# Reordered instruction streams for the mixing start, the third norm with its three-part split, and the first expert job's set-up

A Trainium2 kernel in raw Bass, reviewed for correctness before it was run.

## The reference

~~~python
import math
import jax, jax.numpy as jnp
from jax import lax
import numpy as np
D_MODEL = 1024
BATCH = 1
SEQ = 256
DEPTH = 1
MEM_LEN = 256
D_CONV = 512
CONV_HEADS = 8
D_SSM = 512
SSM_GROUP = 16
SSM_GROUPS = D_SSM // SSM_GROUP
SSM_STATE = 64
CONV_WIDTH = 3
D_IN_PROJ = 3 * D_CONV + D_SSM
D_MIX = D_CONV + D_SSM
XATTN_HEADS = 4
XATTN_HEAD_DIM = D_MODEL // XATTN_HEADS
N_EXPERTS = 32
TOP_K = 4
D_EXPERT = D_MODEL
SWIGLU_LIMIT = 7.0
SWIGLU_ALPHA = 1.702
EXPERT_BLOCK = 256
NORM_EPS = 1e-5
kernel_name = "hybrid_conv_s5_xattn_moe"
def _rmsnorm(x, g):
    xf = x.astype(jnp.float32)
    y = xf * lax.rsqrt(jnp.mean(xf * xf, axis=-1, keepdims=True) + NORM_EPS)
    return (y * g.astype(jnp.float32)).astype(x.dtype)
def _conv_mixer(bg, cg, xc, conv_w):
    v = cg * xc
    conv = lax.conv_general_dilated(
        v, conv_w[:, None, :].astype(v.dtype), window_strides=(1,),
        padding=[(CONV_WIDTH - 1, 0)],
        dimension_numbers=("NWC", "WIO", "NWC"),
        feature_group_count=D_CONV)
    return bg * conv
def _cplx_scan_op(e1, e2):
    a1r, a1i, b1r, b1i = e1
    a2r, a2i, b2r, b2i = e2
    ar = a1r * a2r - a1i * a2i
    ai = a1r * a2i + a1i * a2r
    br = a2r * b1r - a2i * b1i + b2r
    bi = a2r * b1i + a2i * b1r + b2i
    return ar, ai, br, bi
def _ssm_mixer(u, a_re, a_im, log_dt, b_re, b_im, c_re, c_im, d, w_glu):
    bsz, seq, _ = u.shape
    f32 = jnp.float32
    uf = u.astype(f32)
    ug = uf.reshape(bsz, seq, SSM_GROUPS, SSM_GROUP)
    a_re = a_re.astype(f32); a_im = a_im.astype(f32)
    b_re = b_re.astype(f32); b_im = b_im.astype(f32)
    dt = jnp.exp(log_dt.astype(f32))[:, None]
    mag = jnp.exp(dt * a_re)
    abar_re = mag * jnp.cos(dt * a_im)
    abar_im = mag * jnp.sin(dt * a_im)
    den = a_re * a_re + a_im * a_im
    p_re = abar_re - 1.0
    p_im = abar_im
    q_re = (p_re * a_re + p_im * a_im) / den
    q_im = (p_im * a_re - p_re * a_im) / den
    bb_re = q_re[..., None] * b_re - q_im[..., None] * b_im
    bb_im = q_re[..., None] * b_im + q_im[..., None] * b_re
    bu_re = jnp.einsum("blgc,gnc->blgn", ug, bb_re)
    bu_im = jnp.einsum("blgc,gnc->blgn", ug, bb_im)
    ar = jnp.broadcast_to(abar_re, bu_re.shape)
    ai = jnp.broadcast_to(abar_im, bu_re.shape)
    _, _, s_re, s_im = lax.associative_scan(_cplx_scan_op, (ar, ai, bu_re, bu_im), axis=1)
    y = (jnp.einsum("blgn,gcn->blgc", s_re, c_re.astype(f32))
         - jnp.einsum("blgn,gcn->blgc", s_im, c_im.astype(f32)))
    y = y.reshape(bsz, seq, D_SSM) + d.astype(f32) * uf
    y = jax.nn.gelu(y)
    y = y * jax.nn.sigmoid(y @ w_glu.astype(f32))
    return y.astype(u.dtype)
def _cross_attn(h, mem_n, w_q, w_kv, w_o):
    bsz, seq, _ = h.shape
    m = mem_n.shape[1]
    q = (h @ w_q).reshape(bsz, seq, XATTN_HEADS, XATTN_HEAD_DIM)
    kv = mem_n @ w_kv
    k = kv[..., :D_MODEL].reshape(bsz, m, XATTN_HEADS, XATTN_HEAD_DIM)
    v = kv[..., D_MODEL:].reshape(bsz, m, XATTN_HEADS, XATTN_HEAD_DIM)
    s = jnp.einsum("blhd,bmhd->bhlm", q, k).astype(jnp.float32) * (XATTN_HEAD_DIM ** -0.5)
    p = jax.nn.softmax(s, axis=-1).astype(h.dtype)
    o = jnp.einsum("bhlm,bmhd->blhd", p, v).reshape(bsz, seq, D_MODEL)
    return o @ w_o
def _moe(h2d, w_router, b_router, w_gu, b_gu, w_down, b_down):
    n_tok = h2d.shape[0]
    logits = (h2d @ w_router + b_router).astype(jnp.float32)
    top_val, top_idx = lax.top_k(logits, TOP_K)
    gates = jax.nn.softmax(top_val, axis=-1)
    n_assign = n_tok * TOP_K
    e_flat = top_idx.reshape(-1)
    tok_flat = jnp.arange(n_assign, dtype=jnp.int32) // TOP_K
    g_flat = gates.reshape(-1)
    order = jnp.argsort(e_flat)
    e_sorted = e_flat[order]
    tok_sorted = tok_flat[order]
    g_sorted = g_flat[order]
    counts = jnp.bincount(e_flat, length=N_EXPERTS)
    starts = jnp.cumsum(counts) - counts
    padded = (counts + EXPERT_BLOCK - 1) // EXPERT_BLOCK * EXPERT_BLOCK
    pends = jnp.cumsum(padded)
    pstarts = pends - padded
    dest = pstarts[e_sorted] + (jnp.arange(n_assign) - starts[e_sorted])
    n_blocks = -(-(n_assign + N_EXPERTS * (EXPERT_BLOCK - 1)) // EXPERT_BLOCK)
    n_rows = n_blocks * EXPERT_BLOCK
    tok_buf = jnp.zeros((n_rows,), jnp.int32).at[dest].set(tok_sorted)
    g_buf = jnp.zeros((n_rows,), h2d.dtype).at[dest].set(g_sorted.astype(h2d.dtype))
    blk_expert = jnp.minimum(
        jnp.searchsorted(pends, jnp.arange(n_blocks) * EXPERT_BLOCK, side="right"),
        N_EXPERTS - 1)
    def run_block(args):
        tok, g, e = args
        xb = h2d[tok]
        gu = xb @ w_gu[e] + b_gu[e]
        x_glu = jnp.minimum(gu[:, :D_EXPERT], SWIGLU_LIMIT)
        x_lin = jnp.clip(gu[:, D_EXPERT:], -SWIGLU_LIMIT, SWIGLU_LIMIT)
        act = x_glu * jax.nn.sigmoid(SWIGLU_ALPHA * x_glu) * (x_lin + 1.0)
        out = act @ w_down[e] + b_down[e]
        return out * g[:, None]
    out_blocks = lax.map(run_block, (tok_buf.reshape(n_blocks, EXPERT_BLOCK),
                                     g_buf.reshape(n_blocks, EXPERT_BLOCK), blk_expert))
    return jnp.zeros_like(h2d).at[tok_buf].add(out_blocks.reshape(n_rows, D_MODEL))
def setup_inputs(seed: int = 0) -> dict:
    key = jax.random.key(seed)
    ks = jax.random.split(key, 32)
    f32 = jnp.float32
    def nrm(k, shape, scale):
        return jax.random.normal(k, shape, f32) * scale
    def gain(k, shape):
        return 1.0 + 0.02 * jax.random.normal(k, shape, f32)
    L, G, N, C = DEPTH, SSM_GROUPS, SSM_STATE, SSM_GROUP
    n_idx = jnp.arange(N, dtype=f32)
    a_re = -0.5 + 0.01 * jax.random.normal(ks[4], (L, G, N), f32)
    a_im = math.pi * n_idx + 0.01 * jax.random.normal(ks[5], (L, G, N), f32)
    log_dt = jax.random.uniform(ks[6], (L, G), f32, math.log(1e-3), math.log(1e-1))
    return {
        "x": nrm(ks[0], (BATCH, SEQ, D_MODEL), 1.0),
        "mem": nrm(ks[1], (BATCH, MEM_LEN, D_MODEL), 1.0),
        "norm_mix": gain(ks[2], (L, D_MODEL)),
        "w_in": nrm(ks[3], (L, D_MODEL, D_IN_PROJ), D_MODEL ** -0.5),
        "conv_w": nrm(ks[7], (L, CONV_WIDTH, D_CONV), CONV_WIDTH ** -0.5),
        "ssm_a_re": a_re,
        "ssm_a_im": a_im,
        "ssm_log_dt": log_dt,
        "ssm_b_re": nrm(ks[8], (L, G, N, C), (2 * C) ** -0.5),
        "ssm_b_im": nrm(ks[9], (L, G, N, C), (2 * C) ** -0.5),
        "ssm_c_re": nrm(ks[10], (L, G, C, N), (2 * N) ** -0.5),
        "ssm_c_im": nrm(ks[11], (L, G, C, N), (2 * N) ** -0.5),
        "ssm_d": nrm(ks[12], (L, D_SSM), 1.0),
        "w_glu": nrm(ks[13], (L, D_SSM, D_SSM), D_SSM ** -0.5),
        "norm_conv_out": gain(ks[14], (L, D_CONV)),
        "norm_ssm_out": gain(ks[15], (L, D_SSM)),
        "w_out": nrm(ks[16], (L, D_MIX, D_MODEL), D_MIX ** -0.5),
        "norm_xattn": gain(ks[17], (L, D_MODEL)),
        "norm_mem": gain(ks[18], (L, D_MODEL)),
        "w_q": nrm(ks[19], (L, D_MODEL, D_MODEL), D_MODEL ** -0.5),
        "w_kv": nrm(ks[20], (L, D_MODEL, 2 * D_MODEL), D_MODEL ** -0.5),
        "w_o": nrm(ks[21], (L, D_MODEL, D_MODEL), D_MODEL ** -0.5),
        "norm_moe": gain(ks[22], (L, D_MODEL)),
        "w_router": nrm(ks[23], (L, D_MODEL, N_EXPERTS), D_MODEL ** -0.5),
        "b_router": nrm(ks[24], (L, N_EXPERTS), 0.01),
        "w_gu": nrm(ks[25], (L, N_EXPERTS, D_MODEL, 2 * D_EXPERT), D_MODEL ** -0.5),
        "b_gu": nrm(ks[26], (L, N_EXPERTS, 2 * D_EXPERT), 0.01),
        "w_down": nrm(ks[27], (L, N_EXPERTS, D_EXPERT, D_MODEL), D_EXPERT ** -0.5),
        "b_down": nrm(ks[28], (L, N_EXPERTS, D_MODEL), 0.01),
        "norm_final": gain(ks[29], (D_MODEL,)),
    }
def reference(x, mem, norm_mix, w_in, conv_w, ssm_a_re, ssm_a_im, ssm_log_dt,
              ssm_b_re, ssm_b_im, ssm_c_re, ssm_c_im, ssm_d, w_glu,
              norm_conv_out, norm_ssm_out, w_out, norm_xattn, norm_mem,
              w_q, w_kv, w_o, norm_moe, w_router, b_router, w_gu, b_gu,
              w_down, b_down, norm_final):
    bsz, seq, _ = x.shape
    for l in range(DEPTH):
        h = _rmsnorm(x, norm_mix[l])
        proj = h @ w_in[l]
        bg = proj[..., :D_CONV]
        cg = proj[..., D_CONV:2 * D_CONV]
        xc = proj[..., 2 * D_CONV:3 * D_CONV]
        u = proj[..., 3 * D_CONV:]
        y_conv = _rmsnorm(_conv_mixer(bg, cg, xc, conv_w[l]), norm_conv_out[l])
        y_ssm = _rmsnorm(_ssm_mixer(u, ssm_a_re[l], ssm_a_im[l], ssm_log_dt[l],
                                    ssm_b_re[l], ssm_b_im[l], ssm_c_re[l], ssm_c_im[l],
                                    ssm_d[l], w_glu[l]), norm_ssm_out[l])
        x = x + jnp.concatenate([y_conv, y_ssm], axis=-1) @ w_out[l]
        h = _rmsnorm(x, norm_xattn[l])
        m = _rmsnorm(mem, norm_mem[l])
        x = x + _cross_attn(h, m, w_q[l], w_kv[l], w_o[l])
        h = _rmsnorm(x, norm_moe[l])
        y = _moe(h.reshape(bsz * seq, D_MODEL), w_router[l], b_router[l],
                 w_gu[l], b_gu[l], w_down[l], b_down[l])
        x = x + y.reshape(bsz, seq, D_MODEL)
    return _rmsnorm(x, norm_final)
_drawn_inputs = setup_inputs
def setup_inputs(seed=0):
    import zlib
    import numpy as np
    out = dict(_drawn_inputs(seed))
    spreads = {}
    factors = {'ssm_a_re': 64.0,
     'norm_conv_out': 3.53,
     'norm_xattn': 6.362,
     'norm_mem': 8.0,
     'b_router': 21.12,
     'b_gu': 64.0,
     'b_down': 64.0,
     'norm_final': 8.609,
     'norm_moe': 8.0}
    for name, (base, spread) in spreads.items():
        noise = np.random.default_rng([zlib.crc32(name.encode()), seed]).standard_normal(out[name].shape)
        drawn = base * np.exp(spread * noise) if base else spread * noise
        out[name] = __import__('jax').numpy.asarray(drawn.astype(out[name].dtype))
    for name, factor in factors.items():
        out[name] = (out[name] * factor).astype(out[name].dtype)
    return out
~~~

## The kernel before

This version passed the check below.

Parts that the change does not touch are left out, as marked.

~~~python
import math
from contextlib import ExitStack
import concourse.bass as bass
from concourse import mybir
F32 = mybir.dt.float32
BF16 = mybir.dt.bfloat16
I32 = mybir.dt.int32
ALU = mybir.AluOpType
ACT = mybir.ActivationFunctionType
AX = mybir.AxisListType
P = 128
D = 1024
SEQ = 256
TT = SEQ // P
KT = D // P
HALF = 512
D_CONV = 512
CT = D_CONV // P
GROUPS, GCH, NST = 32, 16, 64
ST_TILES = GROUPS * NST // P
HEADS, HD = 4, 256
E = 32
C = 64
TOPK = 4
LIMIT, ALPHA = 7.0, 1.702
EPS = 1e-5
MAX_EXTRA = SEQ * TOPK // (C + 1)
PASSES = SEQ // C - 1
JT = E + MAX_EXTRA + 1
PRE_SLOTS = 9
SLOTS = 12
U_CH, CONV_CH, K_CH, V_CH, GLU_CH, WO_CH, WQ_CH, XO_CH = 0, 2, 8, 12, 16, 17, 21, 25
N_PRE = 29
FIFO_JOBS = 6
TILE_JOB = 5
DVE_LOOP_LINKS = 3
# ... lines 37 to 43 left out
def hybrid_layer(nc, x, mem, norm_mix, w_in, conv_w, ssm_a_re, ssm_a_im, ssm_log_dt, ssm_b_re, ssm_b_im,
# ... lines 45 to 47 left out
    with ctx:
        def sb(name, cols, dt=F32, parts=P):
            return ctx.enter_context(nc.sbuf_tensor(name, [parts, cols], dt))
        def sem(name):
            return ctx.enter_context(nc.semaphore(name))
        W = ctx.enter_context(nc.sbuf_tensor("W", [P, SLOTS, 2 * D], F32))
        R1 = sb("R1", 12288)
        XR = sb("XR", TT * D)
        HT = sb("HT", KT * SEQ)
        MT = sb("MT", KT * SEQ)
        KR = sb("KR", KT * SEQ)
        VR = sb("VR", KT * SEQ)
# ... lines 60 to 67 left out
        SCR = W[:, PRE_SLOTS:SLOTS, :].rearrange("p s n -> p (s n)")
# ... lines 69 to 74 left out
        V = VR[:, :].rearrange("p (t n) -> p t n", t=TT)
# ... lines 76 to 82 left out
        BT = R1[:, 8192:12288].rearrange("p (m j r s) -> p m j r s", m=CT, j=4, r=2)
# ... lines 84 to 101 left out
        PR = SCR[0:16, 4224:6144]
# ... lines 103 to 116 left out
        QT = R1[:, 0:2048].rearrange("p (k t) -> p k t", k=KT)
        PA = R1[:, 2048:4096].rearrange("p (h t m) -> p h t m", h=HEADS, t=TT)
        PT = R1[:, 4096:6144].rearrange("p (h m t) -> p h m t", h=HEADS, m=TT)
        OT = R1[:, 6144:8192].rearrange("p (k t) -> p k t", k=KT)
# ... lines 121 to 134 left out
        IN_BIAS, IN_P, IN_PT, IN_OT, IN_HT, IN_XN, IN_RES, IN_K, IN_V = range(SLOTS, SLOTS + 9)
        EB = R1[:, 0:2048]
# ... lines 137 to 178 left out
        bk = [ctx.enter_context(nc.psum_tensor(f"bank{i}", [P, HALF], F32)) for i in range(8)]
# ... lines 180 to 220 left out
        COS_DVE = 4
# ... lines 222 to 233 left out
        FIRST = len(at)
# ... lines 235 to 243 left out
        def _(sp):
# ... lines 245 to 247 left out
            for r0, src in ((0, norm_mix[0]), (8, norm_mem[0]), (16, norm_xattn[0]), (24, norm_moe[0]),
                            (44, norm_conv_out[0]), (48, norm_ssm_out[0]), (52, ssm_d[0])):
                n = src.shape[0] // P
                sp.dma_start(rows[r0:r0 + n, :], src.rearrange("(r c) -> r c", c=P)).then_inc(rows_ld, 16)
            sp.dma_start(rows[32:44, :], conv_w[0].rearrange("w (r c) -> (w r) c", c=P)).then_inc(rows_ld, 16)
            def slot(n):
                return W[:, n % PRE_SLOTS, :]
# ... lines 255 to 285 left out
            free = {IN_BIAS: ((bias_ready, 1),), IN_K: ((sc_ps, HEADS),), IN_P: ((pt_ps, HEADS),),
                    IN_PT: ((o_ps, HEADS),), IN_V: ((o_ps, HEADS),), IN_OT: ((chunk_used, N_PRE),),
                    IN_HT: ((lg_ps, 1),), IN_RES: ((x_seeded, 1), (xn2_ready, 2), (part_hi[0], 1), (part_hi[1], 1)),
                    IN_XN: ((xr3_ready, 2),)}
            for s in scratch_slots:
# ... lines 291 to 311 left out
                with sp.Fori(E, n_jobs) as t:
                    later_job(t, sp.value_load(job_ei[0:1, bass.ds(t, 1)], min_val=0, max_val=E - 1))
            for t in range(TT):
                for h in range(2):
                    sp.wait_ge(fin_ready, 2 * t + h + 1)
                    sp.dma_start(out[0, t * P:(t + 1) * P, h * HALF:(h + 1) * HALF],
                                 out_n[:, t, h * HALF:(h + 1) * HALF]).then_inc(out_done, 16)
            sp.wait_ge(out_done, 16 * TT * 2)
        @block.tensor
        def _(pe):
            mm, tr = nc.tensor.matmul, nc.tensor.transpose
            def chunk(n):
                pe.wait_ge(full[n % PRE_SLOTS], 16 * (n // PRE_SLOTS + 1))
                return W[:, n % PRE_SLOTS, :]
            pe.wait_ge(consts, 2)
            pe.wait_ge(rows_ld, 16 * 8)
            tr(bk[6][:, 0:56], rows, ident[0:56, 0:56]).then_inc(rows_t, 1)
            def transpose_tokens(src, banks, done, ready, base, halves):
                for t in range(TT):
                    for q, b in enumerate(banks):
                        if halves and q % 2 == 0:
                            pe.wait_ge(ready, base + 2 * t + q // 2 + 1)
                        elif not halves and q == 0:
                            pe.wait_ge(ready, base + t + 1)
                        for k in range(2):
                            last = tr(bk[b][:, k * SEQ + t * P:k * SEQ + (t + 1) * P],
                                      src[:, t, (2 * q + k) * P:(2 * q + k + 1) * P], ident[:, :])
                        if t == TT - 1:
                            last.then_inc(done, 1)
            transpose_tokens(xn, (0, 1, 2, 3), xT_ps, xn_ready, 0, False)
            def proj(q, n, act):
                w = chunk(n).rearrange("p (k n) -> p k n", k=KT)
                if q >= 4:
                    pe.wait_ge(proj_used, q - 3)
                for m in range(2):
                    for k in range(KT):
                        if q in (0, K_CH) and m == 0 and k % 2 == 0:
                            pe.wait_ge(xT_ready if q == 0 else mT_ready, k // 2 + 1)
                        last = mm(bk[q % 4][:, m * SEQ:(m + 1) * SEQ], w[:, k, m * P:(m + 1) * P],
                                  act[:, k, :], start=(k == 0), stop=(k == KT - 1))
                last.then_inc(chunk_used, 1)
            proj(0, 0, hT)
            proj(1, 1, hT)
            pe.wait_ge(par_math, 1)
            for i in range(5):
                last = tr(bk[6][:, 64 + 16 * i:80 + 16 * i], par(8 + i), ident[0:16, 0:16])
            last.then_inc(par_ps, 1)
            proj(2, 2, hT)
            pe.wait_ge(cn_ready, 1)
            for r, b in ((0, 7), (1, 6)):
                if r == 1:
                    pe.wait_ge(pT_ready, 1)
                for m in range(CT):
                    last = tr(bk[b][:, m * P:(m + 1) * P], CNn[:, r, m].rearrange("p w n -> p (w n)"), ident[:, :])
                last.then_inc(bct_ps, 1)
            pe.wait_ge(bd_ready, 1)
            for r, b in ((0, 4), (1, 5)):
                for m in range(CT):
                    last = tr(bk[b][:, m * P:(m + 1) * P],
                              BDn[:, r, 4 * m:4 * m + 4].rearrange("p i w c -> p (i w c)"), ident[:, :])
                last.then_inc(bct_ps, 1)
            proj(3, 3, hT)
            proj(4, 4, hT)
            pe.wait_ge(bct_ready, 4)
            transpose_tokens(mem_n, (4, 5, 6, 7), mT_ps, mn_ready, 0, False)
# ... lines 377 to 431 left out
            last.then_inc(ss_ps, 1)
            def out_proj(first_chunk, n_chunks, act, banks, bank_done, act_ready=None, bank_free=None):
                for i in range(n_chunks):
                    w = chunk(first_chunk + i).rearrange("p (k n) -> p k n", k=2)
# ... lines 436 to 501 left out
            for t in range(TT):
                for k in range(KT):
                    if t == 0 and k % 2 == 0:
                        pe.wait_ge(x2T_ready, k // 2 + 1)
                    last = mm(bk[4][:, E * t:E * (t + 1)], hT[:, k, t * P:(t + 1) * P], wr[:, k, :],
                              start=(k == 0), stop=(k == KT - 1))
            last.then_inc(lg_ps, 1)
            for t in range(TT):
                for h in range(2):
                    last = mm(acc[t][h][:, :], ident[:, :], x_res[:, t, h * HALF:(h + 1) * HALF], start=True,
                              stop=True)
            last.then_inc(x_seeded, 1)
# ... lines 514 to 520 left out
            def gather(t):
                pe.wait_ge(sel_ready, t + 1)
                for k in range(KT):
                    for tt in range(TT):
                        for s in range(3):
                            last = mm(pg_g[:, k * C:(k + 1) * C], xr3[:, tt, s, k * P:(k + 1) * P], sel[:, tt, :],
                                      start=(tt + s == 0), stop=(tt == TT - 1 and s == 2))
                last.then_inc(g_ps, 1)
            def selection_t(t):
                pe.wait_ge(hTe_ready, t + 1)
                for tt in range(TT):
                    last = tr(pg_g[:, tt * P:(tt + 1) * P], selG[:, tt].rearrange("p w c -> p (w c)"), ident[:, :])
                last.then_inc(st_ps, 1)
            def biases(t):
                pe.wait_ge(oh_ready, t + 1)
                for h in range(2):
                    for w, b in ((0, pg_glu), (1, pg_lin)):
                        mm(b[C * h:C * (h + 1), :], oh_cur, bias3[:, w * D + h * HALF:w * D + (h + 1) * HALF],
                           start=True, stop=False)
            gather(0)
            pe.wait_ge(gates_ready, 1)
            for t in range(TT):
                last = tr(bk[6][0:E, t * P:(t + 1) * P], gates[:, t, 0:E], ident[:, :])
            last.then_inc(gT_ps, 1)
            selection_t(0)
            pe.wait_ge(bias_ready, 1)
            biases(0)
            def place(t, c):
                if isinstance(t, int):
                    n = t * SLOTS + c
                    pe.wait_ge(full[at[n]], 16 * filling(n))
                else:
                    n = FIFO_JOBS * SLOTS + c
                    pe.wait_ge(full[at[n]], t * 16 + 16 * (filling(n) - FIFO_JOBS))
                return place_of[at[n]]
            def job(t):
                for k in range(KT):
                    wk = place(t, k)
                    for w, b in ((0, pg_glu), (1, pg_lin)):
                        for h in range(2):
                            last = mm(b[C * h:C * (h + 1), :], hTe[:, k, :],
                                      wk[:, w * D + h * HALF:w * D + (h + 1) * HALF],
                                      start=False, stop=(k == KT - 1))
# ... lines 564 to 575 left out
                for c in range(4):
                    last = tr(pg_t[:, c * P:(c + 1) * P], aa[:, c * P:(c + 1) * P], ident[:, :])
                last.then_inc(actT_ps, 1)
                pe.wait_ge(actT_ready, t + 1)
                for c in range(4):
# ... lines 581 to 586 left out
                    last.then_inc(chunk_used, 1)
                selection_t(t + 1)
                biases(t + 1)
                pe.wait_ge(y_ready, t + 1)
# ... lines 591 to 605 left out
        def _(act):
            A = nc.scalar.activation
            ch = Chain(act, actc)
            for t in range(TT):
                act.dma_start(x_res[:, t, :], x[0, t * P:(t + 1) * P, :]).then_inc(x_ld[t], 16)
            def norm_stats(src, junk, ss, sd, done, ready=None):
                for t in range(TT):
                    if isinstance(ready, list):
# ... lines 614 to 616 left out
                    ch.link(A(junk[:, t, :], src[:, t, :], ACT.Square, accum_out=ss[:, t:t + 1]))
                    A(sd[:, t:t + 1], ss[:, t:t + 1], ACT.Sqrt, bias=eps, scale=1.0 / D).then_inc(done, 1)
            def fetch(func):
                ch.link(A(spare, eps, func))
# ... lines 621 to 631 left out
            def evac(q, dst):
                act.wait_ge(chunk_used, q + 1)
                A(dst, bk[q % 4][:, :].rearrange("p (m t) -> p m t", m=2), ACT.Copy).then_inc(proj_used, 1)
            evac(0, uT[:, 0:2, :])
            evac(1, uT[:, 2:4, :])
            Csv = Cs[:, :].rearrange("p (m t) -> p m t", m=2)
            evac(CONV_CH, Csv)
            for r, b in ((0, 7), (1, 6)):
                act.wait_ge(bct_ps, r + 1)
                A(CTv[:, r], bk[b][:, :].rearrange("p (m c) -> p m c", m=CT), ACT.Copy).then_inc(bct_ready, 1)
            act.wait_ge(consts, 3)
            for r, b in ((0, 4), (1, 5)):
                act.wait_ge(bct_ps, 3 + r)
# ... lines 645 to 671 left out
            for t in range(TT):
                for h in range(2):
                    A(V[:, t, h * HALF:(h + 1) * HALF], bk[2 * t + h][:, :], ACT.Copy).then_inc(v_evac, 1)
            act.wait_ge(chunk_used, GLU_CH + 1)
            for i in range(2):
                A(ge[:, 2 * i:2 * i + 2, :], bk[4 + i][:, :].rearrange("p (m t) -> p m t", m=2),
                  ACT.Sigmoid).then_inc(glu_sig, 1)
            act.wait_ge(ys_ready, 1)
            ch.link(A(sq_s, ysT, ACT.Square))
            for c in range(CT):
                last = A(ysT[:, c, :], ysT[:, c, :], ACT.Copy, scale=gT[:, 48 + c:49 + c])
            last.then_inc(ysg_ready, 1)
            fetch(ACT.Sqrt)
            act.wait_ge(ss_ps, 2)
            for g in range(2):
                for t in range(TT):
                    last = A(sd_cs[:, 2 * g + t:2 * g + t + 1], bk[6][:, 8 * g + 2 * t:8 * g + 2 * t + 1], ACT.Sqrt,
                             bias=eps, scale=1.0 / D_CONV)
            last.then_inc(ss_sd, 1)
            norm_stats(x_res, xn2, ssx, sdx, x1_sd, (x1_ready, 6, 2))
            fetch(ACT.Exp)
            def q_out(h):
                act.wait_ge(chunk_used, WQ_CH + h + 1)
                A(QT[:, 2 * h:2 * h + 2, :], bk[4 + h][:, :].rearrange("p (m t) -> p m t", m=2),
                  ACT.Copy).then_inc(qT_ready, 1)
            def exponentials(h):
                act.wait_ge(mx_ready, h + 1)
                for t in range(TT):
                    last = A(PA[:, h, t, :], bk[h][:, t * SEQ:(t + 1) * SEQ], ACT.Exp,
                             bias=nmx[:, 2 * h + t:2 * h + t + 1], scale=r16[:, t:t + 1],
                             accum_out=sm[:, 2 * h + t:2 * h + t + 1])
                last.then_inc(exp_ready, 1)
            def probs_t_out(h):
                act.wait_ge(pt_ps, h + 1)
                A(PT[:, h], bk[4 + h][:, :].rearrange("p (m t) -> p m t", m=TT), ACT.Copy).then_inc(pt_ready, 1)
            q_out(0)
            for h in range(1, HEADS):
                q_out(h)
                exponentials(h - 1)
            probs_t_out(0)
            exponentials(HEADS - 1)
            for h in range(1, HEADS):
                probs_t_out(h)
            fetch(ACT.Sqrt)
            norm_stats(x_res, xn2, ssx, sdx, x2_sd, (x2_ready, 2, 2))
            fetch(ACT.Exp)
            act.wait_ge(rx_ready, 1)
            for t in (1, 0):
                A(xr3[:, t, 0, :], x_res[:, t, :], ACT.Copy, scale=rsx[:, t:t + 1]).then_inc(part_hi[t], 1)
            for s in (1, 2):
                if s == 2:
                    act.wait_ge(lmax_ready, 1)
                    for t in range(TT):
                        last = A(gexp[:, t, :], lg[:, t, :], ACT.Exp, bias=ngm[:, t:t + 1])
                    last.then_inc(gexp_ready, 1)
                for t in range(TT):
                    act.wait_ge(part_sub[t], s)
                    i = A(xr3[:, t, s, :], xn2[:, t, :], ACT.Copy)
                    i.then_inc(part_hi[t] if s < 2 else xr3_ready, 1)
            fetch(ACT.Sigmoid)
            def job(t):
                act.wait_ge(glu_min, t + 1)
                A(sg, g7, ACT.Sigmoid, scale=ALPHA).then_inc(sig_ready, 1)
                act.wait_ge(chunk_used, t * SLOTS + (N_PRE + SLOTS))
                A(ye, pg_t[:, :], ACT.Copy).then_inc(y_ready, 1)
            job(0)
            job(1)
# ... lines 739 to 742 left out
            with act.If(n_jobs > E):
                with act.Fori(E, n_jobs) as t:
                    job(t)
            fetch(ACT.Sqrt)
            for t in range(TT):
                for h, ss in ((0, ssx), (1, ssm)):
                    act.wait_ge(scattered[2 * t + h], n_jobs)
                    A(junk_n[:, t, h * HALF:(h + 1) * HALF], acc[t][h][:, :], ACT.Square,
                      accum_out=ss[:, t:t + 1]).then_inc(fin_sq, 1)
                act.wait_ge(fin_ss, t + 1)
                A(sdx[:, t:t + 1], rsm[:, t:t + 1], ACT.Sqrt, bias=eps, scale=1.0 / D).then_inc(fin_sd, 1)
        @block.vector
        def _(dve):
            v = nc.vector
            TTo, TS, STT, TC = v.tensor_tensor, v.tensor_scalar, v.scalar_tensor_tensor, v.tensor_copy
            ch = Chain(dve, dvec)
            v.memset(eps, EPS)
            v.memset(ones2, 1.0)
            v.memset(BDn, 0.0)
            v.memset(vp[:, :], 0.0).then_inc(dve_consts, 1)
            def normalise(src, dst, sd, rs, sd_done, done):
                for t in range(TT):
                    dve.wait_ge(sd_done, t + 1)
                    ch.link(v.reciprocal(rs[:, t:t + 1], sd[:, t:t + 1]))
                    TS(dst[:, t, :], src[:, t, :], rs[:, t:t + 1], None, ALU.mult).then_inc(done, 1)
            def gained(dst, banks, g0, ps, ready):
                for q, b in enumerate(banks):
                    dve.wait_ge(ps, q + 1)
                    TTo(dst[:, 2 * q:2 * q + 2, :], bk[b][:, :].rearrange("p (k t) -> p k t", k=2),
                        bc_last(gT[:, g0 + 2 * q:g0 + 2 * q + 2], [P, 2, SEQ]), ALU.mult).then_inc(ready, 1)
            dve.wait_ge(dve_consts, 1)
            normalise(x_res, xn, sdx, rsx, x_sd, xn_ready)
            dve.wait_ge(rows_t, 1)
            TC(gT[:, :], bk[6][:, 0:56]).then_inc(gT_ready, 1)
            dve.wait_ge(gT_ready, 1)
            gained(hT, (0, 1, 2, 3), 0, xT_ps, xT_ready)
            dve.wait_ge(dt_ready, 1)
            dtb = bc_last(par(3)[:, 0:2], [16, 2, NST])
            def wn(ap):
                return ap.rearrange("p (w n) -> p w n", w=2)
            TTo(wn(par(4)), wn(par(0)), dtb, ALU.mult)
            ch.link(TTo(wn(par(5)), wn(par(1)), dtb, ALU.mult))
            MAGIC = 1.5 * 2.0 ** 23
            HI = 6.28125
            LO = 2 * math.pi - HI
            PI_DOWN = 3.1415925
            ch.link(TS(par(7), par(5), 1.0 / (2 * math.pi), MAGIC, ALU.mult, ALU.add))
            ch.link(TS(par(7), par(7), MAGIC, None, ALU.subtract))
            ch.link(STT(par(5), par(7), -HI, par(5), ALU.mult, ALU.add))
            ch.link(STT(par(5), par(7), -LO, par(5), ALU.mult, ALU.add))
            ch.link(TS(par(6), par(5), math.pi / 2, None, ALU.add))
            ch.link(TS(par(7), par(6), math.pi, -2 * math.pi, ALU.is_gt, ALU.mult))
            ch.link(TTo(par(6), par(6), par(7), ALU.add))
            TS(par(6), par(6), PI_DOWN, -PI_DOWN, ALU.min, ALU.max)
            TS(par(5), par(5), PI_DOWN, -PI_DOWN, ALU.min, ALU.max).then_inc(arg_ready, 1)
            TTo(par(13), par(0), par(0), ALU.mult)
            ch.link(TTo(par(14), par(1), par(1), ALU.mult))
# ... lines 800 to 802 left out
            ch.link(TTo(par(7), par(8), par(10), ALU.mult))
            ch.link(TS(par(4), par(4), 1.0, None, ALU.subtract))
            TTo(par(11), par(4), par(0), ALU.mult)
            TTo(par(12), par(7), par(0), ALU.mult)
# ... lines 807 to 813 left out
            normalise(mem_n, mem_n, sdm, rsm, m_sd, mn_ready)
            dve.wait_ge(consts, 4)
            dve.wait_ge(bc_ld, 64)
            for r in range(2):
# ... lines 818 to 835 left out
            v.memset(cosT[:, :, 0:1], 1.0)
            TC(cosT[:, :, 1:2], bc_last(cos1, [P, ST_TILES, 1])).then_inc(pT_ready, 1)
            L, lv = 1, 0
            dve.wait_ge(pT_ready, 1)
# ... lines 840 to 916 left out
            GC = 2.0 * math.sqrt(2.0 / math.pi)
# ... lines 918 to 925 left out
            dve.wait_ge(ss_sd, 1)
            v.reciprocal(r_conv, sd_cs[:, 0:2])
            ch.link(v.reciprocal(r_ssm, sd_cs[:, 2:4]))
            dve.sem_inc(r_ready, 1)
            dve.wait_ge(x2_ld, 16)
            for g, r in ((0, r_conv), (1, r_ssm)):
                for t in range(TT):
                    for h in range(2):
                        b = 2 * t + h
                        dve.wait_ge(*((mix_ps, 3 * g + b + 1) if b < 3 else (chunk_used, WO_CH + 2 * (g + 1))))
                        xs = x_res[:, t, h * HALF:(h + 1) * HALF]
                        if g:
                            dve.wait_ge(x1_ready, 2 * t + h + 1)
                        STT(xs, bk[4 * g + 2 * t + h][:, :], r[:, t:t + 1], xs, ALU.mult, ALU.add).then_inc(x1_ready, 1)
            gained(hT, (0, 1, 2, 3), 16, x1T_ps, x1T_ready)
            dve.wait_ge(x1_sd, 2)
            ch.link(v.reciprocal(rsx, sdx))
            ch.link(TS(r16, rsx, HD ** -0.5, None, ALU.mult))
            def row_max(h):
                dve.wait_ge(sc_ps, h + 1)
                ch.link(v.tensor_reduce(mx[:, 2 * h:2 * h + 2], bk[h][:, :].rearrange("p (t m) -> p t m", t=TT),
                                        AX.X, ALU.max))
                STT(nmx[:, 2 * h:2 * h + 2], mx[:, 2 * h:2 * h + 2], -1.0, r16, ALU.mult, ALU.mult).then_inc(mx_ready, 1)
            def probabilities(h):
                dve.wait_ge(exp_ready, h + 1)
                ch.link(v.reciprocal(rsum[:, 2 * h:2 * h + 2], sm[:, 2 * h:2 * h + 2]))
                for t in range(TT):
                    last = TS(PA[:, h, t, :], PA[:, h, t, :], rsum[:, 2 * h + t:2 * h + t + 1], None, ALU.mult)
                last.then_inc(p_ready, 1)
            for h in range(HEADS):
                row_max(h)
                if h >= 1:
                    probabilities(h - 1)
            probabilities(HEADS - 1)
            for h in range(HEADS):
                dve.wait_ge(o_ps, h + 1)
                TC(OT[:, 2 * h:2 * h + 2, :], bk[h][:, :].rearrange("p (d t) -> p d t", d=2)).then_inc(o_ready, 1)
            for t in range(TT):
                for h in range(2):
                    b = 2 * t + h
                    dve.wait_ge(*((xo_ps, b + 1) if b < 3 else (chunk_used, XO_CH + 4)))
                    xs = x_res[:, t, h * HALF:(h + 1) * HALF]
                    TTo(xs, xs, bk[4 + 2 * t + h][:, :], ALU.add).then_inc(x2_ready, 1)
            dve.wait_ge(consts, 5)
            v.memset(gates, 0.0)
            v.memset(rankm, 0.0)
            gained(hT, (0, 1, 2, 3), 24, x2T_ps, x2T_ready)
            dve.wait_ge(x2_sd, 2)
            v.reciprocal(rsx, sdx).then_inc(rx_ready, 1)
            dve.wait_ge(rx_ready, 1)
            for t in (1, 0):
                TS(xn2[:, t, :], x_res[:, t, :], rsx[:, t:t + 1], None, ALU.mult).then_inc(xn2_ready, 1)
            def rest(s):
                dve.wait_ge(part_hi[0], s + 1)
                TTo(xn2[:, 0, :], xn2[:, 0, :], xr3[:, 0, s, :], ALU.subtract).then_inc(part_sub[0], 1)
            dve.wait_ge(xn2_ready, 2)
            rest(0)
            def select(t, e):
                for tt in range(TT):
                    last = TS(sel[:, tt, :], iota_c, job_b[:, bass.ds(t, 1)], rankm[:, tt, bass.ds(e, 1)],
                              ALU.add, ALU.is_equal)
                return last
            def select_gated(e):
                for tt in range(TT):
                    last = TS(selG[:, tt], sel[:, tt:tt + 1, :].to_broadcast([P, 2, C]), gates[:, tt, bass.ds(e, 1)],
                              None, ALU.mult)
                return last
            def gathered(t):
                dve.wait_ge(g_ps, t + 1)
                TTo(hTe, pg_g[:, :].rearrange("p (k c) -> p k c", k=KT), bc_last(gT[:, 24:32], [P, KT, C]),
                    ALU.mult).then_inc(hTe_ready, 1)
            def back(t):
                dve.wait_ge(st_ps, t + 1)
                for w in range(2):
                    last = TC(STz[C * w:C * (w + 1), w, :], pg_g[C * w:C * (w + 1), 0:SEQ])
                last.then_inc(st_ready, 1)
            dve.wait_ge(wr_ld, 32)
            dve.wait_ge(lg_ps, 1)
            for t in range(TT):
                last = STT(lg[:, t, :], bk[4][:, E * t:E * (t + 1)], rsx[:, t:t + 1], br, ALU.mult, ALU.add)
            ch.link(last)
            for t in range(TT):
                last = v.max(top8[:, t, :], lg[:, t, :])
            ch.link(last)
            TS(ngm, top8[:, :, 0:1].rearrange("p t o -> p (t o)"), -1.0, None, ALU.mult).then_inc(lmax_ready, 1)
            fourth = top8[:, :, TOPK - 1:TOPK].to_broadcast([P, TT, E])
            TTo(gt, lg, fourth, ALU.is_gt)
            ch.link(TTo(eq, lg, fourth, ALU.is_equal))
            for t in range(TT):
                v.tensor_tensor_scan(cum[:, t, :], ones96[:, 0:E], eq[:, t, :], 0.0, ALU.mult, ALU.add)
            ch.link(v.tensor_reduce(need, gt, AX.X, ALU.add))
            ch.link(TS(need, need, -1.0, float(TOPK), ALU.mult, ALU.add))
            for t in range(TT):
                last = STT(cum[:, t, :], cum[:, t, :], need[:, t:t + 1], eq[:, t, :], ALU.is_le, ALU.mult)
            ch.link(last)
            ch.link(TTo(maskf, gt, cum, ALU.add))
            TC(mask16, maskf).then_inc(mask_ready, 1)
            rest(1)
            v.memset(STz, 0.0)
            dve.wait_ge(rank_ps, 1)
            ch.link(STT(rankm[:, :, 0:E], bk[5][:, 0:2 * E].rearrange("p (t e) -> p t e", t=TT), 1.0, maskf,
                        ALU.add, ALU.mult))
            select(0, 0).then_inc(sel_ready, 1)
            TC(oh_cur, onehot[:, 0:1].to_broadcast([96, C])).then_inc(oh_ready, 1)
            dve.wait_ge(gexp_ready, 1)
            ch.link(TTo(gexp, gexp, maskf, ALU.mult))
            ch.link(v.tensor_reduce(gsum, gexp, AX.X, ALU.add))
            ch.link(v.reciprocal(grec, gsum))
            for t in range(TT):
                last = TS(gates[:, t, 0:E], gexp[:, t, :], grec[:, t:t + 1], None, ALU.mult)
            last.then_inc(gates_ready, 1)
            dve.wait_ge(gates_ready, 1)
            dve.wait_ge(sel_ready, 1)
            ch.link(select_gated(0))
            dve.wait_ge(gT_ps, 1)
            TC(gatesT, bk[6][0:E, 0:SEQ]).then_inc(gatesT_ready, 1)
            ch.link(TC(cnt, bk[5][:, 2 * E:3 * E]))
            gathered(0)
            back(0)
            dve.wait_ge(chunk_used, N_PRE + 1)
            ch.link(TC(job_ei[:, 0:E], job_e[:, 0:E]))
            for c in range(PASSES):
                last = TS(flag[:, c * E:(c + 1) * E], cnt, float(C * (c + 1)), None, ALU.is_gt)
            ch.link(last)
            ch.link(v.tensor_tensor_scan(incl, ones96, flag, 0.0, ALU.mult, ALU.add))
            ch.link(TTo(pos, incl, flag, ALU.subtract))
            jf = [P, 8, 96]
            for j in (0, 8):
                ch.link(TTo(eqj, pos.unsqueeze(1).to_broadcast(jf), bc_last(iota_j[:, j:j + 8], jf), ALU.is_equal))
                ch.link(TTo(eqj, eqj, flag.unsqueeze(1).to_broadcast(jf), ALU.mult))
                ch.link(TTo(eqi, eqj, id_b.unsqueeze(1).to_broadcast(jf), ALU.mult))
                ch.link(v.tensor_reduce(job_b[:, E + j:E + j + 8], eqi, AX.X, ALU.add))
                ch.link(TTo(eqi, eqj, id_e.unsqueeze(1).to_broadcast(jf), ALU.mult))
                ch.link(v.tensor_reduce(job_e[:, E + j:E + j + 8], eqi, AX.X, ALU.add))
            TS(n_jobs_i, incl[:, 95:96], float(E), None, ALU.add)
            ch.link(TS(job_ei[:, E:E + 16], job_e[:, E:E + 16], float(E), None, ALU.add))
            dve.sem_inc(jobs_ready, 1)
            dve.wait_ge(jobs_ready, 1)
            lp = Chain(dve, dvel)
            def job(t):
# ... lines 1066 to 1071 left out
                dve.wait_ge(chunk_used, t * SLOTS + (N_PRE + KT))
                TS(g7, pg_glu[:, :], LIMIT, None, ALU.min).then_inc(glu_min, 1)
                lp.link(TS(l7, pg_lin[:, :], LIMIT, -LIMIT, ALU.min, ALU.max))
                dve.wait_ge(glu_min, t + 1)
                lp.link(STT(l7, l7, 1.0, g7, ALU.add, ALU.mult))
                dve.wait_ge(sig_ready, t + 1)
                TTo(aa, l7, sg, ALU.mult).then_inc(act_ready, 1)
                TC(oh_cur, onehot[:, bass.ds(e, 1)].to_broadcast([96, C])).then_inc(oh_ready, 1)
                dve.wait_ge(actT_ps, t + 1)
                TC(actT.rearrange("p (w c) s -> p c w s", w=2),
                   pg_t[:, :].rearrange("p (c w s) -> p c w s", c=4, w=2)).then_inc(actT_ready, 1)
                gathered(t + 1)
# ... lines 1084 to 1095 left out
            for t in range(TT):
                dve.wait_ge(fin_sq, 2 * t + 2)
                TTo(rsm[:, t:t + 1], ssx[:, t:t + 1], ssm[:, t:t + 1], ALU.add).then_inc(fin_ss, 1)
                dve.wait_ge(fin_sd, t + 1)
                ch.link(v.reciprocal(rsx[:, t:t + 1], sdx[:, t:t + 1]))
# ... lines 1101 to 1104 left out
        def _(pool):
# ... lines 1106 to 1109 left out
            g.affine_select(out=ident[:, :], in_=ident[:, :], compare_op=ALU.not_equal, fill=1.0, base=0,
                            pattern=[[-1, P]], channel_multiplier=1).then_inc(consts, 1)
            pool.wait_ge(x_ld[1], 16)
            for r, src in ((0, ssm_b_re), (1, ssm_b_im)):
                pool.dma_start(b_nat[:, r], src[0].rearrange("(i w) n c -> (w n) i c", w=2)).then_inc(bc_ld, 16)
            for r, src in ((0, ssm_c_re), (1, ssm_c_im)):
                pool.dma_start(c_nat[:, r], src[0].rearrange("(m g) c n -> (g c) m n", m=CT)).then_inc(bc_ld, 16)
            g.memset(BT, 0.0).then_inc(consts, 1)
            mrow = tmp_pool[:, 0:32].rearrange("p (a b) -> p a b", a=4)
            ch.link(g.memset(tmp_pool[:, 0:64], 0.0))
# ... lines 1120 to 1181 left out
            pool.wait_ge(y_ps, 4)
            pool.dma_start(x_res, x[0].rearrange("(t p) n -> p t n", p=P)).then_inc(x2_ld, 16)
            pool.wait_ge(bu_ps, ST_TILES)
            for s in range(3):
# ... lines 1186 to 1205 left out
            ch.link(g.memset(onehot, 0.0))
            g.affine_select(out=tri, in_=tri, compare_op=ALU.is_gt, fill=0.0, base=0, pattern=[[1, P]],
                            channel_multiplier=-1)
            for s in range(3):
                ch.link(g.affine_select(out=onehot[:, 0:E], in_=onehot[:, 0:E], compare_op=ALU.not_equal, fill=1.0,
                                        base=-E * s, pattern=[[-1, E]], channel_multiplier=1))
            g.iota(iota_c, [[1, C]], base=1, channel_multiplier=0, allow_small_or_imprecise_dtypes=True)
            g.iota(iota_j, [[1, 16]], base=0, channel_multiplier=0, allow_small_or_imprecise_dtypes=True)
            g.iota(job_e, [[1, JT]], base=0, channel_multiplier=0, allow_small_or_imprecise_dtypes=True)
            g.iota(id_e, [[0, PASSES], [1, E]], base=-E, channel_multiplier=0, allow_small_or_imprecise_dtypes=True)
            ch.link(g.iota(id_b, [[C, PASSES], [0, E]], base=C, channel_multiplier=0,
                           allow_small_or_imprecise_dtypes=True))
            pool.sem_inc(consts, 1)
            for s in range(2):
                if s == 0:
                    pool.wait_ge(xn2_ready, 1)
                pool.wait_ge(part_hi[1], s + 1)
                g.tensor_tensor(xn2[:, 1, :], xn2[:, 1, :], xr3[:, 1, s, :], ALU.subtract).then_inc(part_sub[1], 1)
_INS = ["x", "mem", "norm_mix", "w_in", "conv_w", "ssm_a_re", "ssm_a_im", "ssm_log_dt", "ssm_b_re", "ssm_b_im",
        "ssm_c_re", "ssm_c_im", "ssm_d", "w_glu", "norm_conv_out", "norm_ssm_out", "w_out", "norm_xattn", "norm_mem",
        "w_q", "w_kv", "w_o", "norm_moe", "w_router", "b_router", "w_gu", "b_gu", "w_down", "b_down", "norm_final"]
def kernel(**inputs):
    import numpy as _np
    import concourse.bacc as _bacc
    from concourse import mybir as _mybir
    from concourse.bass_utils import run_bass_kernel_spmd as _run
    nc = _bacc.Bacc("TRN2", target_bir_lowering=False, num_devices=1)
    arrays, args = {}, []
    for name in _INS:
        a = _np.ascontiguousarray(inputs[name])
        arrays[f"in_{name}"] = a
        args.append(nc.dram_tensor(f"in_{name}", a.shape, _mybir.dt.from_np(a.dtype), kind="ExternalInput").ap())
    out = nc.dram_tensor("out_0", (1, SEQ, D), F32, kind="ExternalOutput").ap()
# ... lines 1239 to 1242 left out
~~~

## The change

The change shortens the critical path without touching the arithmetic. The gain-row transpose moves behind the first token transposes. The third norm is handled per token tile, so that scaling and splitting of tile 0 start while tile 1 is still being added. Constant fills move to an earlier idle stretch of the vector engine. For the first expert job, the tensor engine issues the bias matmuls before it waits for the gathered tokens, and the vector engine evacuates the gathered tokens before the transposed gates.

~~~diff
--- before.py
+++ after.py
@@ -323,10 +323,8 @@
             def chunk(n):
                 pe.wait_ge(full[n % PRE_SLOTS], 16 * (n // PRE_SLOTS + 1))
                 return W[:, n % PRE_SLOTS, :]
             pe.wait_ge(consts, 2)
-            pe.wait_ge(rows_ld, 16 * 8)
-            tr(bk[6][:, 0:56], rows, ident[0:56, 0:56]).then_inc(rows_t, 1)
             def transpose_tokens(src, banks, done, ready, base, halves):
                 for t in range(TT):
                     for q, b in enumerate(banks):
                         if halves and q % 2 == 0:
@@ -338,8 +336,10 @@
                                       src[:, t, (2 * q + k) * P:(2 * q + k + 1) * P], ident[:, :])
                         if t == TT - 1:
                             last.then_inc(done, 1)
             transpose_tokens(xn, (0, 1, 2, 3), xT_ps, xn_ready, 0, False)
+            pe.wait_ge(rows_ld, 16 * 8)
+            tr(bk[6][:, 0:56], rows, ident[0:56, 0:56]).then_inc(rows_t, 1)
             def proj(q, n, act):
                 w = chunk(n).rearrange("p (k n) -> p k n", k=KT)
                 if q >= 4:
                     pe.wait_ge(proj_used, q - 3)
@@ -541,11 +541,11 @@
             pe.wait_ge(gates_ready, 1)
             for t in range(TT):
                 last = tr(bk[6][0:E, t * P:(t + 1) * P], gates[:, t, 0:E], ident[:, :])
             last.then_inc(gT_ps, 1)
-            selection_t(0)
             pe.wait_ge(bias_ready, 1)
             biases(0)
+            selection_t(0)
             def place(t, c):
                 if isinstance(t, int):
                     n = t * SLOTS + c
                     pe.wait_ge(full[at[n]], 16 * filling(n))
@@ -712,13 +712,15 @@
             exponentials(HEADS - 1)
             for h in range(1, HEADS):
                 probs_t_out(h)
             fetch(ACT.Sqrt)
-            norm_stats(x_res, xn2, ssx, sdx, x2_sd, (x2_ready, 2, 2))
+            for t in range(TT):
+                act.wait_ge(x2_ready, 2 + 2 * t)
+                ch.link(A(xr3[:, t, 0, :], x_res[:, t, :], ACT.Square, accum_out=ssx[:, t:t + 1]))
+                A(sdx[:, t:t + 1], ssx[:, t:t + 1], ACT.Sqrt, bias=eps, scale=1.0 / D).then_inc(x2_sd, 1)
+                act.wait_ge(rx_ready, t + 1)
+                A(xr3[:, t, 0, :], x_res[:, t, :], ACT.Copy, scale=rsx[:, t:t + 1]).then_inc(part_hi[t], 1)
             fetch(ACT.Exp)
-            act.wait_ge(rx_ready, 1)
-            for t in (1, 0):
-                A(xr3[:, t, 0, :], x_res[:, t, :], ACT.Copy, scale=rsx[:, t:t + 1]).then_inc(part_hi[t], 1)
             for s in (1, 2):
                 if s == 2:
                     act.wait_ge(lmax_ready, 1)
                     for t in range(TT):
@@ -765,9 +767,9 @@
                     dve.wait_ge(sd_done, t + 1)
                     ch.link(v.reciprocal(rs[:, t:t + 1], sd[:, t:t + 1]))
                     TS(dst[:, t, :], src[:, t, :], rs[:, t:t + 1], None, ALU.mult).then_inc(done, 1)
             def gained(dst, banks, g0, ps, ready):
-                for q, b in enumerate(banks):
+                for q, b in ((b % 4, b) for b in banks):
                     dve.wait_ge(ps, q + 1)
                     TTo(dst[:, 2 * q:2 * q + 2, :], bk[b][:, :].rearrange("p (k t) -> p k t", k=2),
                         bc_last(gT[:, g0 + 2 * q:g0 + 2 * q + 2], [P, 2, SEQ]), ALU.mult).then_inc(ready, 1)
             dve.wait_ge(dve_consts, 1)
@@ -959,28 +961,37 @@
             probabilities(HEADS - 1)
             for h in range(HEADS):
                 dve.wait_ge(o_ps, h + 1)
                 TC(OT[:, 2 * h:2 * h + 2, :], bk[h][:, :].rearrange("p (d t) -> p d t", d=2)).then_inc(o_ready, 1)
+            v.memset(STz, 0.0)
+            dve.wait_ge(consts, 5)
+            v.memset(gates, 0.0)
+            v.memset(rankm, 0.0)
+            def factor(t):
+                dve.wait_ge(x2_sd, t + 1)
+                v.reciprocal(rsx[:, t:t + 1], sdx[:, t:t + 1]).then_inc(rx_ready, 1)
+            def scaled(t):
+                dve.wait_ge(rx_ready, t + 1)
+                TS(xn2[:, t, :], x_res[:, t, :], rsx[:, t:t + 1], None, ALU.mult).then_inc(xn2_ready, 1)
             for t in range(TT):
                 for h in range(2):
                     b = 2 * t + h
                     dve.wait_ge(*((xo_ps, b + 1) if b < 3 else (chunk_used, XO_CH + 4)))
                     xs = x_res[:, t, h * HALF:(h + 1) * HALF]
                     TTo(xs, xs, bk[4 + 2 * t + h][:, :], ALU.add).then_inc(x2_ready, 1)
-            dve.wait_ge(consts, 5)
-            v.memset(gates, 0.0)
-            v.memset(rankm, 0.0)
-            gained(hT, (0, 1, 2, 3), 24, x2T_ps, x2T_ready)
-            dve.wait_ge(x2_sd, 2)
-            v.reciprocal(rsx, sdx).then_inc(rx_ready, 1)
-            dve.wait_ge(rx_ready, 1)
-            for t in (1, 0):
-                TS(xn2[:, t, :], x_res[:, t, :], rsx[:, t:t + 1], None, ALU.mult).then_inc(xn2_ready, 1)
+                if t == 0:
+                    factor(0)
+                    scaled(0)
+            gained(hT, (0, 1), 24, x2T_ps, x2T_ready)
+            factor(1)
+            gained(hT, (2, 3), 24, x2T_ps, x2T_ready)
+            scaled(1)
             def rest(s):
                 dve.wait_ge(part_hi[0], s + 1)
                 TTo(xn2[:, 0, :], xn2[:, 0, :], xr3[:, 0, s, :], ALU.subtract).then_inc(part_sub[0], 1)
-            dve.wait_ge(xn2_ready, 2)
-            rest(0)
+            for s in range(2):
+                dve.wait_ge(xn2_ready, 1)
+                rest(s)
             def select(t, e):
                 for tt in range(TT):
                     last = TS(sel[:, tt, :], iota_c, job_b[:, bass.ds(t, 1)], rankm[:, tt, bass.ds(e, 1)],
                               ALU.add, ALU.is_equal)
@@ -1019,10 +1030,8 @@
                 last = STT(cum[:, t, :], cum[:, t, :], need[:, t:t + 1], eq[:, t, :], ALU.is_le, ALU.mult)
             ch.link(last)
             ch.link(TTo(maskf, gt, cum, ALU.add))
             TC(mask16, maskf).then_inc(mask_ready, 1)
-            rest(1)
-            v.memset(STz, 0.0)
             dve.wait_ge(rank_ps, 1)
             ch.link(STT(rankm[:, :, 0:E], bk[5][:, 0:2 * E].rearrange("p (t e) -> p t e", t=TT), 1.0, maskf,
                         ALU.add, ALU.mult))
             select(0, 0).then_inc(sel_ready, 1)
@@ -1036,12 +1045,12 @@
             last.then_inc(gates_ready, 1)
             dve.wait_ge(gates_ready, 1)
             dve.wait_ge(sel_ready, 1)
             ch.link(select_gated(0))
+            ch.link(TC(cnt, bk[5][:, 2 * E:3 * E]))
+            gathered(0)
             dve.wait_ge(gT_ps, 1)
             TC(gatesT, bk[6][0:E, 0:SEQ]).then_inc(gatesT_ready, 1)
-            ch.link(TC(cnt, bk[5][:, 2 * E:3 * E]))
-            gathered(0)
             back(0)
             dve.wait_ge(chunk_used, N_PRE + 1)
             ch.link(TC(job_ei[:, 0:E], job_e[:, 0:E]))
             for c in range(PASSES):
@@ -1217,9 +1226,9 @@
                            allow_small_or_imprecise_dtypes=True))
             pool.sem_inc(consts, 1)
             for s in range(2):
                 if s == 0:
-                    pool.wait_ge(xn2_ready, 1)
+                    pool.wait_ge(xn2_ready, 2)
                 pool.wait_ge(part_hi[1], s + 1)
                 g.tensor_tensor(xn2[:, 1, :], xn2[:, 1, :], xr3[:, 1, s, :], ALU.subtract).then_inc(part_sub[1], 1)
 _INS = ["x", "mem", "norm_mix", "w_in", "conv_w", "ssm_a_re", "ssm_a_im", "ssm_log_dt", "ssm_b_re", "ssm_b_im",
         "ssm_c_re", "ssm_c_im", "ssm_d", "w_glu", "norm_conv_out", "norm_ssm_out", "w_out", "norm_xattn", "norm_mem",
~~~

## The check

The check is the build for the chip, then a run in the instruction-level simulator with its race detector on. The run must end, and the outputs must be finite and agree with the reference within bounds. The ways it can end:

A. it passes
B. a data race: two accesses to the same memory (SBUF, PSUM or DRAM) that nothing orders, a PSUM bank conflict among them
C. a semaphore race: a wait that different increments can meet, or an increment or clear that is not ordered with a wait and can change what the wait sees
D. deadlock or hang: instructions wait on each other for ever, whether the build finds the cycle, the simulator stops, or the run times out
E. NaN or inf turns up in an output or on the way
F. wrong values: finite, but they differ from the reference by more than the check allows
G. a read of memory that was never written or still holds another tile's data, or an access out of bounds
H. the build refuses the kernel: no space, an operand or instruction that the hardware rules do not allow, or a check of the builder such as low-precision accumulation
I. the chip stops the program with an error

## The review, before the run

**Gain rows.** The transpose into `bk[6][:, 0:56]` now follows the xn transposes. DVE still waits `rows_t` after `normalise`, which needs nothing from that transpose. `rows_ld` reaches 16*8. Safe.

**`gained`.** `b % 4` gives q = 0..3 for banks (0,1,2,3) and (4,5,6,7), and q = 2, 3 for the split call `(2, 3)`. The waits and the gain columns still match. Safe.

**Third norm.**
- `x2_ready` 2 starts ACT on tile 0. `x2_sd` 1 releases `factor(0)`, and `rx_ready` 1 releases both ACT's Copy and `scaled(0)`.
- DVE then adds tile 1. `x2_ready` 4, `x2_sd` 2 and `rx_ready` 2 follow. No cycle.
- The Square result goes to `xr3[:, t, 0, :]` as junk. `ch.link` orders it before the Copy over the same bytes, and the sum goes to `ssx` through `accum_out`.
- `xr3` is now written earlier, at `x2_ready` 2. It must outlive the jobs, so it should not lie in a recycled place such as `IN_OT`. Its exact address is not shown.

**Split.**
- `rest(0)` needs `part_hi[0]` 1. ACT's s=1 copy needs `part_sub[0]` 1, and `rest(1)` needs `part_hi[0]` 2.
- None of these waits on `lmax_ready`, so moving `rest(1)` earlier cannot hang.
- Pool's `xn2_ready` 2 matches `scaled(1)` now being second. `IN_RES` still sees all its counts.

**Fills.** `STz` is zeroed earlier, before `consts` 5. Its allocation is not shown, so a little doubt remains. The earlier `consts` 5 wait hangs only if Pool needs x2, and nothing shown says so.

**First expert job: the least trusted place.** PE now runs `gather(0)`, waits `gates_ready` 1, transposes gates into `bk[6]`, waits `bias_ready` 1, runs `biases(0)`, then `selection_t(0)`.

Before the change, `selection_t(0)` came first. Its `pe.wait_ge(hTe_ready, t + 1)` was met only by `gathered(0)`, which DVE issued after `TC(gatesT, bk[6][0:E, 0:SEQ])` and `TC(cnt, bk[5][:, 2 * E:3 * E])`. That wait therefore also protected banks 5 and 6 from `biases(0)`. It now comes after `biases(0)`.

Whether the banks coincide can be counted.
- `acc` takes four whole banks. They cannot be 4, 5 or 6. The seeds are written straight after `lg_ps`, while logits in 4 are still to be read, and before ranks land in 5 and gates in 6.
- `pg_g`, `pg_glu`, `pg_lin` and `pg_t` take the other four banks, all distinct, because `biases(t + 1)` and `selection_t(t + 1)` run before `y_ready`.
- `pg_g` is neither 5 nor 6. In the passing version `gather(0)` would have destroyed `cnt`, or the gate transpose would have destroyed the gathered tokens.
- So at least one of banks 5 and 6 is `pg_glu` or `pg_lin`, whichever way they are assigned.

`biases(0)` writes partitions 0–127 and all 512 columns of both banks with `start=True`. The waits before it, after `gather(0)`, are:
- `gates_ready` 1, incremented before `select_gated(0)`, hence before both reads;
- `oh_ready` 1, which is earlier still;
- `bias_ready` 1. No visible DVE line after `gates_ready` increments it, and neither Pool's nor ACT's stream at that point has a later source.

So nothing orders DVE's read of `cnt` (bank 5) or `gatesT` (bank 6) against the PE overwrite. `gatesT` has even moved later, behind `gathered(0)`. After `gates_ready`, PE has two transposes to do. DVE has two gated selections and a link before `cnt`, so the overlap may be real in time too.

The Trainium skill's page "PSUM — Partial Sum Buffer" says a TensorE write and a VectorE read in one bank and quadrant collide, and need a semaphore. Later jobs keep `selection_t(t + 1)` before `biases(t + 1)` and are unaffected.

If the detector missed this, `cnt` would hold bias values and the extra-job table would be wrong. The detector should report it first.

A 0.06, B 0.86, C 0.01, D 0.02, E 0.01, F 0.02, G 0.01, H 0.01, I 0.00

Forecast: B

## The result

The version failed with a data race.

~~~text
PsumBankConflict: PSUM bank conflict (core 0): DVE READ(bank5) and the earlier PE WRITE(bank5) both use PSUM bank 5, partitions 0-31, and nothing orders them: the earlier instruction is PE instruction #659 and engine DVE is only synchronized with PE instructions through #607. Two engines may not access one 2048-byte PSUM bank within the same 32-partition quadrant at the same time, reads included and whether or not their bytes overlap (here partitions 0-63 on PE and 0-127 on DVE): the bank is one single-ported RAM per partition and the hardware does not arbitrate. On trn2 the NEFF runs to completion and NRT reports TRAINIUM_NC_ERROR_TYPE_PSUM_COLLISION (NRT_EXEC_COMPLETED_WITH_ERR, code 1004), a colliding read can return corrupted data and a colliding Activation or DVE write is mostly dropped; measured for every pairing of a PE write, an Activation read or write and a DVE read or write in one block, clean across quadrants and across banks. Order the two with a semaphore wait, or put them on different banks. (neuron-cc's scheduler fences such pairs, in a pass concourse does not run; Tile serializes the accesses to each PSUM bank.)
Prior Instruction I-1320 :  PE Matmult out=[dt.float32@bank5_set:[[512, 64], [1, 512]]] in=[dt.bfloat16@MT_set+1024:[[4096, 96], [1, 512]], dt.bfloat16@R1_set+3328:[[24576, 96], [1, 64]]] start_tensor_calc=True stop_tensor_calc=False tile_size=(128, 64) tile_position=(0, 0) 
Current Instruction I-3220 : DVE TensorCopy wait:S[dve_step]>=88 out=[dt.float32@R1_set+586:[[12288, 128], [1, 32]]] in=[dt.float32@bank5_set+64:[[512, 128], [1, 32]]]  update:S[dve_step]++1
~~~

## The repair

A later version passed the same check. Against the failing version:

~~~diff
--- before.py
+++ after.py
@@ -762,21 +762,21 @@
             v.memset(ones2, 1.0)
             v.memset(BDn, 0.0)
             v.memset(vp[:, :], 0.0).then_inc(dve_consts, 1)
             def normalise(src, dst, sd, rs, sd_done, done):
                 for t in range(TT):
                     dve.wait_ge(sd_done, t + 1)
                     ch.link(v.reciprocal(rs[:, t:t + 1], sd[:, t:t + 1]))
                     TS(dst[:, t, :], src[:, t, :], rs[:, t:t + 1], None, ALU.mult).then_inc(done, 1)
             def gained(dst, banks, g0, ps, ready):
-                for q, b in ((b % 4, b) for b in banks):
+                for q in banks:
                     dve.wait_ge(ps, q + 1)
-                    TTo(dst[:, 2 * q:2 * q + 2, :], bk[b][:, :].rearrange("p (k t) -> p k t", k=2),
+                    TTo(dst[:, 2 * q:2 * q + 2, :], bk[q][:, :].rearrange("p (k t) -> p k t", k=2),
                         bc_last(gT[:, g0 + 2 * q:g0 + 2 * q + 2], [P, 2, SEQ]), ALU.mult).then_inc(ready, 1)
             dve.wait_ge(dve_consts, 1)
             normalise(x_res, xn, sdx, rsx, x_sd, xn_ready)
             dve.wait_ge(rows_t, 1)
             TC(gT[:, :], bk[6][:, 0:56]).then_inc(gT_ready, 1)
             dve.wait_ge(gT_ready, 1)
             gained(hT, (0, 1, 2, 3), 0, xT_ps, xT_ready)
             dve.wait_ge(dt_ready, 1)
             dtb = bc_last(par(3)[:, 0:2], [16, 2, NST])
@@ -1029,30 +1029,30 @@
             for t in range(TT):
                 last = STT(cum[:, t, :], cum[:, t, :], need[:, t:t + 1], eq[:, t, :], ALU.is_le, ALU.mult)
             ch.link(last)
             ch.link(TTo(maskf, gt, cum, ALU.add))
             TC(mask16, maskf).then_inc(mask_ready, 1)
             dve.wait_ge(rank_ps, 1)
             ch.link(STT(rankm[:, :, 0:E], bk[5][:, 0:2 * E].rearrange("p (t e) -> p t e", t=TT), 1.0, maskf,
                         ALU.add, ALU.mult))
             select(0, 0).then_inc(sel_ready, 1)
+            ch.link(TC(cnt, bk[5][:, 2 * E:3 * E]))
             TC(oh_cur, onehot[:, 0:1].to_broadcast([96, C])).then_inc(oh_ready, 1)
             dve.wait_ge(gexp_ready, 1)
             ch.link(TTo(gexp, gexp, maskf, ALU.mult))
             ch.link(v.tensor_reduce(gsum, gexp, AX.X, ALU.add))
             ch.link(v.reciprocal(grec, gsum))
             for t in range(TT):
                 last = TS(gates[:, t, 0:E], gexp[:, t, :], grec[:, t:t + 1], None, ALU.mult)
             last.then_inc(gates_ready, 1)
             dve.wait_ge(gates_ready, 1)
             dve.wait_ge(sel_ready, 1)
             ch.link(select_gated(0))
-            ch.link(TC(cnt, bk[5][:, 2 * E:3 * E]))
             gathered(0)
             dve.wait_ge(gT_ps, 1)
             TC(gatesT, bk[6][0:E, 0:SEQ]).then_inc(gatesT_ready, 1)
             back(0)
             dve.wait_ge(chunk_used, N_PRE + 1)
             ch.link(TC(job_ei[:, 0:E], job_e[:, 0:E]))
             for c in range(PASSES):
                 last = TS(flag[:, c * E:(c + 1) * E], cnt, float(C * (c + 1)), None, ALU.is_gt)
             ch.link(last)
~~~

## Which parts matter

Each of these was run through the same check:

- only the part of the repair at lines 771 to 773 (from `for q, b in ((b % 4, b) for b in banks):`) of the failing version: failed with a data race, as before
- only the part of the repair at lines 1038 to 1038 (from `TC(oh_cur, onehot[:, 0:1].to_broadcast([96, C])).then_inc(oh_ready, 1)`) of the failing version: failed with a data race, as before
- only the part of the repair at lines 1049 to 1049 (from `ch.link(TC(cnt, bk[5][:, 2 * E:3 * E]))`) of the failing version: passed the check

## Why

**The fault.** In the failing version the tensor engine runs `biases(0)` before `selection_t(0)`. The vector engine still reads the expert counts from bank 5 late, with `ch.link(TC(cnt, bk[5][:, 2 * E:3 * E]))` after `select_gated(0)`.

`biases(0)` is preceded by waits on `sel_ready` 1 (in `gather(0)`), `gates_ready` 1, `bias_ready` 1 and `oh_ready` 1. DVE increments `sel_ready`, `gates_ready` and `oh_ready` before it issues the count copy. None of them says that the copy is done.

Before the change, `selection_t(0)` stood first. Its `pe.wait_ge(hTe_ready, t + 1)` is met by `gathered(0)`, which DVE issues after the count copy. That wait kept bank 5 until the counts were read, and the swap moved it behind the matmuls it protected.

**The message.** The PE write takes a 96-partition, 64-column operand and a 512-column one, with start set and stop clear. That is the matmul in `biases`; its partitions 0-63 mean h = 0. It must be `biases(0)`, because `biases(1)` runs only after `selection_t(0)` has seen `hTe_ready`.

The numbers agree. If #607 is the last rank matmul, `gather(0)` adds 8 × 2 × 3 = 48 instructions and the gate transposes 2, giving #657. The second bias matmul (w = 1, h = 0) is then #659. Its offset w * D + h * HALF = 1024 matches `MT_set+1024` if `bias3` starts at `MT`. So bank 5 is most likely `pg_lin`. The DVE read is columns 64 to 95 of bank 5, `2 * E:3 * E`, which is the count copy.

**The repair.** It moves the count copy up to just before `TC(oh_cur, ...).then_inc(oh_ready, 1)`, with a chain link between. `biases(0)` already waits on `oh_ready` 1, so the bank is written only after the counts are out. That is a real ordering, and the complete repair passed.

The parts need careful reading.
- The insertion at 1038 alone still fails, because the old read at 1049 remains and still races.
- The deletion at 1049 alone passes, but it is no cure. It removes the only visible write of `cnt`, while `TS(flag..., cnt, ...)` still reads it. The message places `cnt` in `R1` at column 586, inside the columns that earlier held `QT`, so the read finds old data of the kernel's own rather than unwritten memory. The flags for extra jobs are then built from stale bytes.
- Lines 771 to 773 have nothing to do with it: with bank numbers 0 to 3, `b % 4` is `b`, and that part alone fails as before.

A pass with the deletion alone is consistent with no expert exceeding 64 tokens in the checked inputs, or with stale values that happen to do no harm. A surplus job whose offset in `job_b` is at or above its expert's token count selects nothing, so it adds nothing; stale counts that differ between partitions need not give such offsets. The runs do not say which case holds.

**Bank 6.** `TC(gatesT, bk[6][0:E, 0:SEQ])` also stays after `gathered(0)`, and the repaired version passes with it there. So `biases(0)` does not race with that read.

**Not settled.** The bank assignments are not printed. The two-line move without the rename was not run, nor was putting `selection_t(0)` back in front of `biases(0)`.

## On a chip

Yes, if the two overlap: the skill page "PSUM — Partial Sum Buffer" says that a TensorE write and a VectorE read in one bank and quadrant raise a collision error (status 1004) and that colliding reads mostly return wrong data. Even without an overlap in time, the code lets the bias matmul overwrite the counts before they are copied, so an expert with more than 64 tokens could lose its extra job. Whether the timing on a chip brings this about is not shown.

## The review in hindsight

The letter and the cause were right. The deciding step was asking what the moved wait had protected: the `hTe_ready` wait "therefore also protected banks 5 and 6 from `biases(0)`", and none of the waits left in front of `biases(0)` comes after the count copy. Counting banks by elimination then showed that at least one of banks 5 and 6 had to be a bias target although the assignments are not printed.

One claim went too far: "nothing orders DVE's read of `cnt` (bank 5) or `gatesT` (bank 6)". The counting proved only that at least one of the two banks is `pg_glu` or `pg_lin`. The repaired version leaves the `gatesT` read after `gathered(0)` and passes, so that half is not borne out. The fallback that a missed race would leave the extra-job table wrong was also stated without checking whether any expert passes 64 tokens; the run with the copy deleted passed the check.

## What to carry to other kernels

When a step that contains a semaphore wait is moved later, list every instruction it used to precede, and find for each PSUM bank they write what now orders the last read by another engine. A semaphore incremented before a read on the same engine does not show that the read is done. Here the cure was to move the read, together with its chain link, in front of an increment that the writer already waits on. When a part of a repair passes by deleting a read, check that its result is still produced: a pass on one set of inputs does not show that the value is unused.
